# A change to a kernel

A Trainium2 kernel in Tile. Each change is traced through the code before it is run; then its result is given, and at the end why.

## The inputs

From the reference program:

~~~python
D_MODEL = 1024
BATCH = 1
SEQ = 256
DEPTH = 2
CHUNK = 64
N_META = 16
EPS = 1e-6
GLA_HEADS = 4
GLA_DV = D_MODEL // 2 // GLA_HEADS
GLA_DK = GLA_DV // 2
GLA_LOWRANK = 16
GLA_TAU = 16.0
FOX_DH = 64
FOX_HEADS = D_MODEL // 2 // FOX_DH
Q_BLOCK = 128
FORGET_BIAS_INIT = 4.0
D_FF = 128 * (-(-8 * D_MODEL // (3 * 128)))
CONV_W = 3
GLA_WIDTH = GLA_HEADS * GLA_DV
FOX_WIDTH = FOX_HEADS * FOX_DH
MIX_WIDTH = GLA_WIDTH + FOX_WIDTH
IN_SIZES = (GLA_HEADS * GLA_DK, GLA_HEADS * GLA_DK, GLA_WIDTH, GLA_WIDTH, GLA_LOWRANK,
            FOX_WIDTH, FOX_WIDTH, FOX_WIDTH, FOX_HEADS)
N_IN = sum(IN_SIZES)
DEPTH_2 = 1
ATTN_HEADS = 8
ATTN_KV_HEADS = 2
ATTN_HEAD_DIM = 64
Q_PER_KV = ATTN_HEADS // ATTN_KV_HEADS
WINDOW = 128
ATTN_BLOCK = WINDOW
ATTN_WIDTH = ATTN_HEADS * ATTN_HEAD_DIM
KV_WIDTH = ATTN_KV_HEADS * ATTN_HEAD_DIM
HGRN_HEADS = 4
HGRN_KEY_DIM = 128
HGRN_VAL_DIM = 128
HGRN_WIDTH = HGRN_HEADS * HGRN_VAL_DIM
HGRN_KEY_WIDTH = HGRN_HEADS * HGRN_KEY_DIM
def setup_inputs(seed=0):
    out = dict(first_inputs(seed))
    for name, value in second_inputs(seed + 1).items():
        if name != "x":
            out[name + "_2"] = value
    return out
def setup_inputs(seed=0):
    import zlib
    import numpy as np
    out = dict(_drawn_inputs(seed))
    spreads = {}
    factors = {'gla_norm': 2.797,
     'ln1_pre_2': 4.45,
     'ln1_post_2': 8.0,
     'ln2_post_2': 36.013,
     'attn_sinks_2': 21.648,
     'attn_out_norm_2': 5.398,
     'hgrn_lb_2': 8.0,
     'hgrn_out_norm_2': 8.0,
     'b_router_group_2': 3.673,
     'b_router_expert_2': 6.757}
    for name, (base, spread) in spreads.items():
        noise = np.random.default_rng([zlib.crc32(name.encode()), seed]).standard_normal(out[name].shape)
        drawn = base * np.exp(spread * noise) if base else spread * noise
        out[name] = __import__('jax').numpy.asarray(drawn.astype(out[name].dtype))
    for name, factor in factors.items():
        out[name] = (out[name] * factor).astype(out[name].dtype)
    return out
~~~

## The kernel

This version passes the check below. Parts that the changes do not touch are left out, as marked.

~~~python
from contextlib import ExitStack
import concourse.bass as bass
import concourse.tile as tile
from concourse import mybir
from concourse._compat import with_exitstack
F32 = mybir.dt.float32
F32R = mybir.dt.float32r
BF = mybir.dt.bfloat16
I32 = mybir.dt.int32
U32 = mybir.dt.uint32
AF = mybir.ActivationFunctionType
OP = mybir.AluOpType
AX = mybir.AxisListType
PSUM = bass.MemoryType.PSUM
# ... lines 15 to 19 left out
def kernel_body(ctx: ExitStack, tc: tile.TileContext, a: dict, out: bass.AP, dump=None):
# ... lines 21 to 37 left out
    def bank(tag, bufs, shape=(128, 512), dtype=F32):
# ... lines 39 to 43 left out
    def lg_bank(shape=(128, 512)):
        return bank("lg", 2, shape)
# ... lines 46 to 89 left out
    W = {"q": [], "next": 0, "tiles": {}, "from": {}}
# ... lines 91 to 96 left out
        W["tiles"][l, "sm"] = wsm
    def wsm_copy(l):
        wsm = W["tiles"][l, "sm"]
# ... lines 100 to 141 left out
        W["tiles"][key] = v
# ... lines 143 to 145 left out
        del W["tiles"][key]
# ... lines 147 to 159 left out
                srcs = [(slice(64 * j, 64 * j + 64), W["tiles"][2, "i", j][:, :, m * 64:(m + 1) * 64])
                        for j in range(2)]
                kk = 8
            elif key[1] == "o":
                kk, v = 8, W["tiles"][key]
# ... lines 165 to 168 left out
                v = W["tiles"][key]
# ... lines 170 to 335 left out
    v = W["tiles"][key][:, :, 0:128]
# ... lines 337 to 339 left out
    for k in range(8):
        tag = ("mm", "lg", "lg", "mm", "at", "at", "o0", "o1")[k]
# ... lines 342 to 364 left out
    def squares():
        for g in range(2):
# ... lines 367 to 369 left out
            dve.tensor_reduce(ac, sq.rearrange("p k t -> p t k"), axis=AX.X, op=OP.add)
        dve.tensor_tensor(acc, acc, ac, op=OP.add)
    identb = const.tile([128, 128], BF)
    before = const.tile([128, 128], BF)
# ... lines 374 to 397 left out
    def late_setup():
# ... lines 399 to 405 left out
        dve.tensor_scalar(identb, jp, 0.0, None, op0=OP.is_equal)
        dve.tensor_scalar(before, jp, 0.0, None, op0=OP.is_gt)
# ... lines 408 to 416 left out
    def later_setup():
# ... lines 418 to 439 left out
        act.activation(th, cols("c_2"), AF.Exp, scale=-1.0)
        act.activation(lt[:, 1:3], lt[:, 1:3], AF.Exp)
# ... lines 442 to 453 left out
    def ada_step(*at_):
# ... lines 455 to 460 left out
        w, s_ = W["tiles"][("ada", g, k)], silu_c[:, k:k + 1]
        for b, o in enumerate(ada_ps[g]):
            v = w[:, b * 512:(b + 1) * 512]
            if b < 2:
                if k == 0:
                    dve.tensor_scalar(o, v, s_, None, op0=OP.mult)
                else:
                    dve.scalar_tensor_tensor(o, v, s_, o, op0=OP.mult, op1=OP.add)
            elif k == 0:
                act.activation(o, v, AF.Copy, scale=s_)
            else:
                t = slots.tile([128, 512], F32, name="adat", tag=("osq", "gob")[b - 2], bufs=b - 1)
                act.activation(t, v, AF.Copy, scale=s_)
# ... lines 474 to 481 left out
    def ada_end(g):
        m = ada_ps[g, "m"]
        pt = at_bank((128, 4, 128))
        for s_ in range(4):
            pe.transpose(pt[:, s_], m[:, s_ * 128:(s_ + 1) * 128], ident)
# ... lines 487 to 531 left out
    for l in range(2):
# ... lines 533 to 535 left out
        def fox_v():
            while "B" not in qkv:
                yield
            qkv["fvt"] = token_major("fvt", qkv["fv"], lg_bank)
            yield
        def fox():
            fvt, fvm = qkv["fvt"]
            o_t = [bank("o%d" % i, 1, (128, 8, 64)) for i in range(2)]
            den = [slots.tile([128, 8], F32, name="den", tag="den%d" % i, bufs=1) for i in range(3)]
            obs = [None] * 3
            st = {}
            def logits(j, i):
                nk = 144 + 128 * i
                t0 = 16 + 128 * i
                assert "cb" in qkv
                lgs = [lg_bank((128, nk)) for _ in range(2)]
                for p in range(2):
                    pe.matmul(lgs[p], nsel[:, 2 * j + p, :], cb[:, 0:nk], start=True, stop=False)
                    pe.matmul(lgs[p][:, t0:t0 + 128], identb, cmask, start=False, stop=False)
                for p in range(2):
                    r = slice(64 * p, 64 * p + 64)
                    pe.matmul(lgs[p], qkv["fq"][j][r, t0:t0 + 128], qkv["fk"][j][r, 0:nk], start=False, stop=True)
                for p in range(2):
                    h = 2 * j + p
                    lg = lgs[p]
                    mx = sm((128, 1), "mx", 4)
                    dve.tensor_reduce(mx, lg, axis=AX.X, op=OP.max, negate=True)
                    e = slot("tmp", 8, name="e")
                    act.activation(e[:, :nk], lg, AF.Exp, bias=mx, accum_out=den[i][:, h:h + 1])
                    st[h, i] = e
# ... lines 566 to 587 left out
            def norm(i):
# ... lines 589 to 593 left out
                dve.tensor_reduce(f[:n, 0], sq[:n].rearrange("p (a b) -> p a b", a=8), axis=AX.X, op=OP.add)
                dve.reciprocal(f[:n, 1], den[i][:n])
# ... lines 596 to 606 left out
            def meta1():
                lgs.extend(lg_bank((16, 4, 16)) for _ in range(2))
                for h in range(8):
                    r = slice(64 * (h % 2), 64 * (h % 2) + 64)
                    lg = lgs[h % 2][:, h // 2]
                    pe.matmul(lg, nsel[:, h, :16], cb[:, 0:16], start=True, stop=False)
                    pe.matmul(lg, identb[:16, :16], cmask[:16, :16], start=False, stop=False)
                    pe.matmul(lg, qkv["fq"][h // 2][r, 0:16], qkv["fk"][h // 2][r, 0:16], start=False, stop=True)
# ... lines 615 to 617 left out
                for p in range(2):
                    dve.tensor_reduce(mx[:, p], lgs[p], axis=AX.X, op=OP.max)
                    dve.tensor_tensor(ev[:, p], lgs[p], mx[:, p, :, None].to_broadcast([16, 4, 16]), op=OP.subtract)
                act.activation(e, e, AF.Exp)
                dve.tensor_reduce(den[2][:16], e, axis=AX.X, op=OP.add)
# ... lines 623 to 630 left out
            def meta3(pm):
                o_t[2] = lg_bank((16, 8, 64))
                for h in range(8):
                    pe.matmul(o_t[2][:, h], pm[:, h], fvm[:, h * 64:h * 64 + 64], start=True, stop=True)
            todo = [(j, i) for j in range(4) for i in (0, 1)]
# ... lines 636 to 648 left out
            for s in range(len(todo) + 8):
                if 2 <= s < len(todo) + 2:
                    pv(*todo[s - 2])
                if 1 <= s <= len(todo):
                    turn(*todo[s - 1])
                if s < len(todo):
                    logits(*todo[s])
                if s == len(todo):
                    live.append(meta())
                if s == len(todo) + 1:
                    nf[0] = norm(0)
                if s == len(todo) + 2:
                    nf[1] = norm(1)
                if s == len(todo) + 4:
                    norm2(0, *nf[0])
                if s == len(todo) + 5:
                    norm2(1, *nf[1])
                if s >= len(todo) + 6:
                    while obs[2] is None:
                        yield
                    if s == len(todo) + 6:
                        yield
                    for c in (0, 1) if s == len(todo) + 6 else (2, 3):
# ... lines 672 to 682 left out
        def gla_k():
# ... lines 684 to 686 left out
            for p in range(2):
# ... lines 688 to 692 left out
                act.activation(dB[p], dB[p], AF.Exp, scale=1.0 / 16)
                act.activation(dec[:, p], Bc[p][:, 79:272:64], AF.Exp, scale=1.0 / 16)
# ... lines 695 to 741 left out
        def gla_o():
# ... lines 743 to 746 left out
            for par in range(2):
# ... lines 748 to 767 left out
                dve.tensor_reduce(f[:, 0, 0:4], sq.rearrange("p (a b) -> p a b", a=4), axis=AX.X, op=OP.add)
                dve.tensor_reduce(f[:16, 0, 4:6], sqm.rearrange("p (a b) -> p a b", a=2), axis=AX.X, op=OP.add)
# ... lines 770 to 800 left out
        def log_gates():
# ... lines 802 to 804 left out
            act.activation(zz[:, 2], gates, AF.Identity, bias=bfor[:, l:l + 1])
# ... lines 806 to 809 left out
            for p, pz in enumerate(pzs):
                act.activation(zz[:, p], pz, AF.Identity, bias=col("b_alpha", l * 2 + p))
            act.activation(ez, zz, AF.Abs)
            yield
            act.activation(ez, ez, AF.Exp, scale=-1.0)
            yield
            act.activation(ez, ez, AF.Ln, bias=1.0)
# ... lines 817 to 859 left out
        for n, _ in IN_TILES:
            for half in range(2):
                tick()
                po = mm_bank() if u > (0 if l else 1) else lg_bank((128, NT))
# ... lines 864 to 918 left out
        for j, half in OUT_ORDER:
# ... lines 920 to 925 left out
            for h in range(2):
                m = 2 * j + h
                if half == 0:
                    pos[m] = bank("o%d" % h, 1, (128, NN)) if j == 2 else (mm_bank if j == 1 else lg_bank)((128, NN))
# ... lines 930 to 940 left out
        def conv_1(po, c, st):
# ... lines 942 to 947 left out
            act.activation(t, hs[:, D0:NN], AF.Identity, bias=conv_bias(l, c), scale=conv_col(l, 2, c))
# ... lines 949 to 972 left out
        for j in range(11):
            for t in range(2):
                for half in range(2):
                    tick()
                    u = 4 * j + 2 * t + half
                    po = (mm_bank if u > 1 else lg_bank)((128, NN))
# ... lines 979 to 1022 left out
        def down_2(m, xh, xl, g, n, src, sq):
            dve.scalar_tensor_tensor(xl[:, :n], src, g, xh[:, :n].bitcast(F32), op0=OP.mult, op1=OP.subtract)
            if m:
                for s_, ac in zip(sq, (acc, acc2)):
                    dve.tensor_tensor(ac[:, :NO], ac[:, :NO], s_[:, :NO], op=OP.add)
            if l:
                pool.tensor_tensor(src, src, col("final_norm", m).to_broadcast([128, 256]), op=OP.mult)
        for j in range(4):
            pos = [(lg_bank if j % 2 else mm_bank)((128, NO)) for _ in range(2)]
# ... lines 1032 to 1051 left out
    po0 = lg_bank((128, 258))
# ... lines 1053 to 1088 left out
    alibi = sh[4][:, 0:1024].bitcast(BF).rearrange("p (a b) -> p a b", a=8)
# ... lines 1090 to 1097 left out
    def setup2():
# ... lines 1099 to 1114 left out
        for g in range(4):
            for h in (2 * g, 2 * g + 1):
                dve.scalar_tensor_tensor(alibi[:, h], dist, -(2.0 ** -(h + 1)), bad, op0=OP.mult, op1=OP.add)
# ... lines 1118 to 1136 left out
            act.activation(arow[:, 4 * q:4 * q + 4], pt, AF.Copy)
            yield
        for q in range(2):
            for i in range(2):
                pt = at_bank((128, 4, 128))
                for c in range(4):
                    pe.transpose(pt[:, c], hT[:, 4 * q + c, 16 + i * 128:144 + i * 128], ident)
                xt[q, i] = pt
            for i in range(2):
                act.activation(xv[:, i, 4 * q:4 * q + 4], xt[q, i], AF.Copy, scale=rr[:, i:i + 1])
            yield
        pt = at_bank((128, 64))
        for k in range(8):
            pe.matmul(pt, mod(3)[:, k:k + 1].to_broadcast([128, 128]), wr[:, k], start=k == 0, stop=k == 7)
        dve.tensor_tensor(lrow, pt, br, op=OP.add)
        dve.tensor_tensor(wrg, wr, gains[:, 2, :, None].to_broadcast([128, 8, 64]), op=OP.mult)
        yield
    H = {}
    def gates():
        F = H["F"]
        B, LF, EB, EMB = [q4(n) for n in ("hb", "lf", "eb", "emb")]
        H["EB"], H["kd"] = EB, EMB
        halves = (slice(0, 2), slice(2, 4))
        for s_ in halves:
            act.activation(LF[:, s_], F[:, s_], AF.Ln)
        yield
        for s_ in halves:
            dve.tensor_tensor_scan(B[:, s_].rearrange("p a b -> p (a b)"), reset32,
                                   LF[:, s_].rearrange("p a b -> p (a b)"), 0.0, op0=OP.mult, op1=OP.add)
        yield
        for s_ in halves:
            bv = B[:, s_].rearrange("p a (c s) -> p (a c) s", c=8)
            dve.tensor_tensor(LF[:, s_].rearrange("p a (c s) -> p (a c) s", c=8),
                              bv[:, :, 31:32].to_broadcast([128, 16, 32]), bv, op=OP.subtract)
        yield
        for s_ in halves:
            act.activation(LF[:, s_], LF[:, s_], AF.Exp)
            dve.tensor_scalar(F[:, s_], F[:, s_], -1.0, 1.0, op0=OP.mult, op1=OP.add)
        yield
        for s_ in halves:
            act.activation(EMB[:, s_], B[:, s_], AF.Exp, scale=-1.0)
            pool.tensor_tensor(LF[:, s_], F[:, s_], LF[:, s_], op=OP.mult)
        yield
        for s_ in halves:
            act.activation(EB[:, s_], B[:, s_], AF.Exp)
            dve.tensor_tensor(EMB[:, s_], F[:, s_], EMB[:, s_], op=OP.mult)
        dec = H["dec"] = c1("dec", 1, (4, 8))
        act.activation(dec, B[:, :, 31:256:32], AF.Exp)
        yield
        yield
        ket = H["ket"] = [q4("ke%d" % e).rearrange("p (i h) (b k) -> p i (h b) k", i=2, b=2) for e in range(2)]
        for i in range(2):
            pt = at_bank((128, 4, 128))
            for h in range(4):
                pe.transpose(pt[:, h], LF[:, h, i * 128:(i + 1) * 128], ident)
            act.activation(ket[0][:, i], pt, AF.Copy, scale=par[:, 0:1])
            dve.tensor_scalar(ket[1][:, i], pt, par[:, 1:2], None, op0=OP.mult)
            yield
    def scores():
        qd, kd = H["Q"], H["kd"]
        pa = at_bank((128, 2, 4, 32))
        for i in range(2):
            for h in range(4):
                for g in range(4):
                    c = slice(128 * i + 32 * g, 128 * i + 32 * g + 32)
                    pe.matmul(pa[32 * g:32 * g + 32, i, h], kd[:, h, c], qd[:, h, c], start=True, stop=True)
        for g in range(4):
            q = slice(32 * g, 32 * g + 32)
            dve.tensor_tensor(aBD[q, :, :, q], pa[q], c32[q, None, None, :].to_broadcast([32, 2, 4, 32]), op=OP.mult)
        H["scores"] = 1
        yield
    def head(h):
        ih = H.pop(("ih", h))
        pt = at_bank((128, 2, 128))
        for i in range(2):
            pe.transpose(pt[:, i], ih[:, i * 128:(i + 1) * 128], ident)
        vt = sh[5][:, 1024 + 256 * h:1280 + 256 * h].rearrange("p (i d) -> p i d", i=2)
        act.activation(vt, pt, AF.Copy)
        yield
        yield
# ... lines 1217 to 1223 stand in the diff
        act.activation(S[:, 0], pu[0][:, 0], AF.Copy)
        for c in range(1, 7):
            dve.scalar_tensor_tensor(S[:, c], S[:, c - 1], H["dec"][:, h, c:c + 1], pu[(c % 4) // 2][:, 2 * (c // 4) + c % 2], op0=OP.mult,
                                     op1=OP.add)
        yield
        while "swa" not in H:
            yield
        if h == 0:
            H["o"] = [bank("o%d" % i, 1, (128, 4, 128)) for i in range(2)]
        ho, qd = H["o"], H["Q"]
        for i in range(2):
            pe.matmul(ho[i][:, h], aBD[:, i, h], vt[:, i], start=True, stop=False, skip_group_check=True)
            for g in range(4):
                c = 4 * i + g
                if c:
                    pe.matmul(ho[i][32 * g:32 * g + 32, h], qd[:, h, 32 * c:32 * c + 32], S[:, c - 1],
                              start=False, stop=g == 3, skip_group_check=True)
        if h == 3:
            live.append(hgrn_norm())
    mix2 = [None] * 8
    def hgrn_norm():
        for r in SHARED[:3] + SHARED[5:6]:
            stream_load(r)
        hob, fs = [], []
        for i in range(2):
            sq = c1("sq", 2, (512,), F32)
            act.activation(sq, H["o"][i].rearrange("p a b -> p (a b)"), AF.Square)
            f = sm((128, 2, 4), "hf")
            dve.tensor_reduce(f[:, 0], sq.rearrange("p (a b) -> p a b", a=4), axis=AX.X, op=OP.add)
            dve.tensor_scalar(f[:, 0], f[:, 0], 1.0 / 128, EPS, op0=OP.mult, op1=OP.add)
            pool.tensor_tensor(f[:, 1], f[:, 0], nhalf[:, :4], op=OP.pow)
            fs.append(f)
        yield
        yield
        for i in range(2):
            ob = w2k("hob").rearrange("p (a b) -> p a b", a=4)
            dve.tensor_tensor(ob, H["o"][i], fs[i][:, 1, :, None].to_broadcast([128, 4, 128]), op=OP.mult)
            hob.append(ob)
        yield
        for h in range(4):
            while ("g", h, "done") not in H:
                yield
            pt = at_bank((128, 256))
            for i in range(2):
                pe.transpose(pt[:, i * 128:(i + 1) * 128], hob[i][:, h], ident)
            t = sh[7][:, 1024 + h % 2 * 256:1280 + h % 2 * 256]
            dve.tensor_tensor(t, pt, H["G"][:, h], op=OP.mult)
            mh, ml = xslot("xh"), xslot("xl")
            g = hgain[:, h:h + 1]
            act.activation(mh[:, A2], t, AF.Copy, scale=g)
            dve.scalar_tensor_tensor(ml[:, A2], t, g, mh[:, A2].bitcast(F32), op0=OP.mult, op1=OP.subtract)
            mix2[4 + h] = (mh, ml)
            if h == 3:
                stream_load(SHARED[7])
            if h % 2:
                yield
    def swa():
        kT, sv = H["kT"], H["sv"]
        po = [bank("o%d" % i, 1, (128, 8, 64)) for i in range(2)]
        den = [sm((128, 8), "sden%d" % i, 1) for i in range(2)]
        nms = [sm((128, 4, 2), "snm%d" % i, 1) for i in range(2)]
        ons = [w2k("on").rearrange("p (a b) -> p a b", a=8) for i in range(2)]
        fs = [sm((128, 4), "sf%d" % i, 1) for i in range(2)]
# ... lines 1287 to 1306 stand in the diff
            n = i + 1
            pt = at_bank((128, 2, n, 128))
            for g in range(2):
                for b in range(n):
                    pe.transpose(pt[:, g, b], e[:, g, b * 128:(b + 1) * 128], ident)
            pT = sh[3][:, 1024 + j % 2 * 512:1536 + j % 2 * 512]
            pT = pT[:, 0:256 * n].rearrange("p (g b q) -> p g b q", g=2, b=n)
            if i:
                dve.tensor_copy(pT[:, 0], pt[:, 0])
                act.activation(pT[:, 1], pt[:, 1], AF.Copy)
            else:
                dve.tensor_copy(pT, pt)
            st[i, j] = pT
        def pv(i, j):
            pT = st.pop((i, j))
            for g in range(2):
                for b in range(i + 1):
                    pe.matmul(po[i][:, 4 * g + j], pT[:, g, b], sv[:, b, 64 * g:64 * g + 64], start=b == 0, stop=b == i)
        def norm(i, s_):
            f = fs[i]
            if s_ == 0:
                es = sm((128, 8), "ses")
                ev = es.rearrange("p (g j) -> p j g", g=2)
                dve.tensor_tensor(ev, nms[i], sink[:, 0].rearrange("p (g j) -> p j g", g=2), op=OP.add)
                act.activation(es, es, AF.Exp)
                dve.tensor_tensor(den[i], den[i], es, op=OP.add)
                dve.reciprocal(den[i], den[i])
            elif s_ == 1:
                dve.tensor_tensor(ons[i], po[i], den[i][:, :, None].to_broadcast([128, 8, 64]), op=OP.mult)
                sq = c1("sq", 2, (512,), F32)
                act.activation(sq, ons[i].rearrange("p a b -> p (a b)"), AF.Square, accum_out=f[:, 0:1])
                dve.tensor_scalar(f[:, 1:2], f[:, 0:1], 1.0 / 512, EPS, op0=OP.mult, op1=OP.add)
                pool.tensor_tensor(f[:, 2:3], f[:, 1:2], nhalf[:, :1], op=OP.pow)
            else:
                act.activation(ons[i], ons[i], AF.Copy, scale=f[:, 2:3])
        todo = [(i, j) for i in range(2) for j in range(4)]
        n = len(todo)
# ... lines 1344 to 1353 stand in the diff
            if s_ == n + 3:
                H["swa"] = 1
            yield
        H["on"] = [o.rearrange("p a b -> p (a b)") for o in ons]
        stream_load(SHARED[3]), stream_load(SHARED[4])
        swa_out(0)
        yield
    def swa_out(c):
        pt = at_bank((128, 256))
        for i in range(2):
            pe.transpose(pt[:, i * 128:(i + 1) * 128], H["on"][i][:, c * 128:(c + 1) * 128], ident)
        if c < 1:
            mh, ml = [c1("mx", 2, (256,), F32R) for _ in range(2)]
        else:
            mh, ml = xslot("xh"), xslot("xl")
        g = col("attn_out_norm_2", c)
        act.activation(mh[:, A2], pt, AF.Copy, scale=g)
        dve.scalar_tensor_tensor(ml[:, A2], pt, g, mh[:, A2].bitcast(F32), op0=OP.mult, op1=OP.subtract)
        mix2[c] = (mh, ml)
    rb = {}
    def silu2(th, t, dst, kind, h):
        dve.scalar_tensor_tensor(dst, th[:, A2], 1.0, t[:, A2], op0=OP.add, op1=OP.mult)
        if kind == "h":
            dve.scalar_tensor_tensor(dst, dst, 0.5, H["EB"][:, h], op0=OP.mult, op1=OP.mult)
        H[kind, h, "done"] = 1
        if (kind, h) == ("g", 3):
            stream_load(SHARED[6])
    def proj_out(kind, h, po):
        t = ct()
        b = t[:, B2]
        if kind == "q":
            dve.scalar_tensor_tensor(t, po[:, :257], 0.125, rb["rbc"][:, :257], op0=OP.mult, op1=OP.mult)
        else:
            dve.tensor_tensor(t, po[:, :257], rb["rbc"][:, :257], op=OP.mult)
        if kind == "f":
            if "F" not in H:
                H["F"] = q4("f")
            F = H["F"][:, h]
            act.activation(F, t[:, A2], AF.Sigmoid, bias=b)
            at(1, lambda: dve.tensor_scalar(F, F, lt[:, 4, h:h + 1], lt[:, 3, h:h + 1], op0=OP.mult, op1=OP.add))
            if h == 3:
                at(1, lambda: live.append(gates()))
        elif kind in ("h", "g"):
            if h == 0:
                H["Q" if kind == "h" else "G"] = q4("q") if kind == "h" else sh[7][:, 0:1024].rearrange("p (a b) -> p a b", a=4)
            act.activation(t[:, A2], t[:, A2], AF.Identity, bias=b)
            th = ct()
            act.activation(th[:, A2], t[:, A2], AF.Tanh, scale=0.5)
            at(1, silu2, th, t, H["Q" if kind == "h" else "G"][:, h], kind, h)
            if (kind, h) == ("h", 3):
                at(2, lambda: live.append(scores()))
        else:
            if kind == "q":
                o = sh[4][:, 1024 + 256 * h:1280 + 256 * h]
            else:
                o = ct()[:, :256] if kind == "v" else sh[7][:, 1792:2048] if kind == "k" else pj()
            act.activation(o, t[:, A2], AF.Identity, bias=b)
            if kind == "k":
                H["kT"] = o
            elif kind == "v":
                at(1, values, o)
            elif kind == "q":
                H.setdefault("qT", []).append(o)
                if h == 3:
                    at(1, lambda: live.append(swa()))
            else:
                H["ih", h] = o
                at(1, lambda: live.append(head(h)))
    def values(vT):
        pt = at_bank((128, 2, 128))
        for i in range(2):
            pe.transpose(pt[:, i], vT[:, i * 128:(i + 1) * 128], ident)
        H["sv"] = sh[7][:, 1536:1792].rearrange("p (a b) -> p a b", a=2)
        act.activation(H["sv"], pt, AF.Copy)
    live.append(setup2())
    units = [("f", h) for h in range(4)] + [("k", 0), ("v", 0)] + [(n, h) for n in "qhig" for h in range(4)]
    for u, (kind, h) in enumerate(units):
        if u == 0:
            at(2, proj_out, kind, h, po0, first=True)
            continue
        tick()
        po = (lg_bank if u < 2 else mm_bank)((128, 258))
# ... lines 1436 to 1443 left out
        at(1, proj_out, kind, h, po, first=u != 1)
        pump()
    tick()
    while "on" not in H:
        pump()
        tick()
    pm = [[f((128, 512)) for _ in range(2)] for f in (mm_bank, lg_bank)]
# ... lines 1451 to 1487 left out
    def mean_sq(i, d, c, src):
        sq = c1("sq", 2, (512,)).rearrange("p (a b) -> p a b", a=4)
        act.activation(sq, src, AF.Square, accum_out=ss[:, i, c + d:c + d + 1])
# ... lines 1491 to 1623 left out
    def gather(p, q, tag="g"):
# ... lines 1625 to 1628 left out
        for c in range(4):
# ... lines 1630 to 1633 left out
            else:
                act.activation(XG[p][:, k], pg[:, c], AF.Identity, bias=bb, scale=g)
    def places(p):
# ... lines 1637 to 1647 left out
        for s in range(n):
            r = slice(m * s, m * s + m)
            dve.tensor_reduce(WS[p][r], pt[r, 256 + 2 * s:258 + 2 * s], axis=AX.X, op=OP.add)
# ... lines 1651 to 1660 left out
                                  W["tiles"][3, n, GROUPS[p][s]][:, k], start=k == 0, stop=k == 7,
# ... lines 1662 to 1685 left out
                    pe.matmul(pd[r], hm[:, f, r], W["tiles"][3, "down", GROUPS[p][s]][:, f, c0:c1], start=f == 0,
                              stop=f == 1, skip_group_check=True)
# ... lines 1688 to 1742 left out
    def ranks(step):
        sq_ = [128, NV, NV]
        cmp = t3.tile(sq_, F32, name="cmp", tag="yh" if step else "yl", bufs=1) if step < 2 else W["cmp"]
        if step == 0:
            dve.tensor_tensor(cmp, key[:, None, :].to_broadcast(sq_), key[:, :, None].to_broadcast(sq_), op=OP.is_gt)
            dve.tensor_reduce(rank, cmp, axis=AX.X, op=OP.add)
# ... lines 1749 to 1753 left out
        else:
            order = c3("key", 1, (32,))[:, 0:NV]
            dve.tensor_reduce(order, cmp, axis=AX.X, op=OP.add)
            dve.tensor_copy(W["order"], order)
    act.activation(gx, gx, AF.Exp)
    act.activation(wt[:, 1], wt[:, 1], AF.Exp)
# ... lines 1760 to 1766 left out
    dve.tensor_reduce(wt[:, 0], gx, axis=AX.X, op=OP.add)
# ... lines 1768 to 1782 left out
    def by_rank():
# ... lines 1784 to 1786 left out
        for src, o in ((proc[:, None, None, :].to_broadcast([128, 2, 2, 32]), pi),
                       (pos[:, None].to_broadcast([128, 2, 2, 32]), pv)):
            dve.tensor_tensor(t4, oh, src, op=OP.mult)
            dve.tensor_reduce(o, t4, axis=AX.X, op=OP.add)
# ... lines 1791 to 1800 left out
        dve.tensor_reduce(mx, t4[:, 0], axis=AX.XY, op=OP.max)
        return mx
    over = c3("over", 1, (1,), I32)
    def most_over(mx):
        pt = b3("g", 1, (128,))
        pe.transpose(pt[0:1, :], mx, ident)
        dve.tensor_reduce(over[0:1], pt[0:1, :], axis=AX.X, op=OP.max)
    def dense():
# ... lines 1809 to 1814 left out
        for i in range(2):
            h2T = t3.tile([128, 8, 128], F32, name="h2T", tag="xg%d" % (1 - LAST % 2), bufs=1)
            for k in range(8):
# ... lines 1818 to 1821 left out
                act.activation(h2T[:, k], pz, AF.Identity, bias=mod(3)[:, k:k + 1], scale=gains[:, 2, k:k + 1])
# ... lines 1823 to 1852 left out
    def last_sq(i, d):
        if "fin" not in W:
            W["fin"], W["res"] = [raw_tile(*R1).rearrange("p (d m) -> p d m", d=4) for _ in range(2)]
        act.activation(W["fin"][:, 2 * i + d], y[i][d], AF.Square, accum_out=ss[:, i, d:d + 1])
# ... lines 1857 to 1931 left out
~~~

## The check

Each version is built for the chip and then run in the instruction-level simulator with its race detector on. The run must end, and the outputs must be finite and agree with the reference within bounds. A version can fail by a data race, a semaphore race, a deadlock, NaN or inf, wrong values, a read of memory that it has not written, or a refusal by the build. The simulator fills memory that was never written with NaN and refuses most reads of bytes that still belong to an earlier tile. Tile gives a tile its slot at its first write; tiles of one tag take their slots in the order in which the code first writes them, while other ready work may be reordered; a deadlock over slots is found when the kernel is built.

## Change 1, to the kernel above

~~~diff
--- before.py
+++ after.py
@@ -1217,7 +1217,7 @@
         while "scores" not in H:
             yield
         pu = [lg_bank((128, 4, 128)) for _ in range(2)]
-        for c in range(7):
+        for c in (0, 2, 1, 3, 4, 6, 5):
             i, r = c // 4, slice(64 * ((c % 4) // 2), 64 * ((c % 4) // 2) + 64)
             pe.matmul(pu[(c % 4) // 2][:, 2 * i + c % 2], H["ket"][c % 2][r, i, h], vt[r, i], start=True, stop=True)
         S = q4("S%d" % h).rearrange("p a b -> p (a b)")[:, :896].rearrange("p (c b) -> p c b", c=7)
@@ -1287,20 +1287,18 @@
         st = {}
         def logits(i, j):
             nk = 128 * (i + 1)
-            lg = [lg_bank((128, nk)) for g in range(2)]
+            lg = lg_bank((128, 2, nk))
             nm = nms[i][:, j]
             for g in range(2):
-                pe.matmul(lg[g], identb, alibi[:, 4 * g + j, 256 - nk:256], start=True, stop=False)
-            for g in range(2):
                 r = slice(64 * g, 64 * g + 64)
-                pe.matmul(lg[g], H["qT"][j][r, i * 128:(i + 1) * 128], kT[r, 0:nk], start=False, stop=True)
-            for g in range(2):
-                dve.tensor_reduce(nm[:, g:g + 1], lg[g], axis=AX.X, op=OP.max, negate=True)
+                pe.matmul(lg[:, g], identb, alibi[:, 4 * g + j, 256 - nk:256], start=True, stop=False)
+                pe.matmul(lg[:, g], H["qT"][j][r, i * 128:(i + 1) * 128], kT[r, 0:nk], start=False, stop=True)
+            dve.tensor_reduce(nm, lg, axis=AX.X, op=OP.max, negate=True)
             dve.tensor_tensor(nm, nm, sink[:, 1, j:8:4], op=OP.min)
             e = sh[3][:, j % 2 * 512:j % 2 * 512 + 512].rearrange("p (a b) -> p a b", a=2)
             for g in range(2):
                 h = 4 * g + j
-                act.activation(e[:, g, :nk], lg[g], AF.Exp, bias=nm[:, g:g + 1], accum_out=den[i][:, h:h + 1])
+                act.activation(e[:, g, :nk], lg[:, g], AF.Exp, bias=nm[:, g:g + 1], accum_out=den[i][:, h:h + 1])
             st[i, j] = e
         def turn(i, j):
             e = st[i, j]
@@ -1344,10 +1342,10 @@
         for s_ in range(n + 5):
             if 2 <= s_ < n + 2:
                 pv(*todo[s_ - 2])
+            if s_ < n:
+                logits(*todo[s_])
             if 1 <= s_ <= n:
                 turn(*todo[s_ - 1])
-            if s_ < n:
-                logits(*todo[s_])
             for i, base in enumerate((6, n + 2)):
                 if 0 <= s_ - base < 3:
                     norm(i, s_ - base)
~~~

### Trace

**Step 1. The hunks.**
- Hunk 1, in `head`: the loop over `c` changes from `range(7)` to `(0, 2, 1, 3, 4, 6, 5)`. It touches the two `pu` banks (tag `lg`) and reads `H["ket"]` and `vt`.
- Hunk 2, in `swa.logits`: two `lg` banks of shape (128, nk) become one of shape (128, 2, nk). The matmuls are regrouped per `g`, the two reduces become one, and the Exp reads `lg[:, g]`.
- Hunk 3, in the `swa` loop: `logits(s_)` is now emitted before `turn(s_-1)`. It touches `e` and `pT` in `sh[3]`, `st`, and the tags `lg` and `at`.

**Step 2. Hunk 1: does the new order still write every column once?** The line is `pu[(c % 4) // 2][:, 2 * i + c % 2]` with `i = c // 4`.
- c=0: pu[0] column 0, rows 0:64.
- c=2: pu[1] column 0, rows 64:128.
- c=1: pu[0] column 1. c=3: pu[1] column 1.
- c=4: i=1, pu[0] column 2.
- c=6: pu[1] column 2, rows 64:128.
- c=5: pu[0] column 3.

All seven values occur once. The reads `pu[(c % 4) // 2][:, 2 * (c // 4) + c % 2]` for c=1..6, and `pu[0][:, 0]`, find the same places.

**Step 3. Hunk 1: row tiles and flags.** Neighbouring matmuls now sit on different row halves and may run together. The Trainium skill's PSUM page warns that writes from different row tiles into one bank at the same time collide. Here rows 0:64 go only to pu[0] and rows 64:128 only to pu[1], which are two live tiles in two banks. Each matmul is a whole group with `start=True`; clearing the bank's bits leaves the data of earlier columns, and nothing accumulates on them later. The place is sound.

**Step 4. Hunk 2: size and shapes.** For i=0, nk=128, so the tile is 2·128·4 = 1024 bytes. For i=1, nk=256, so it is 2·256·4 = 2048 bytes, exactly one bank. Each matmul writes nk ≤ 256 columns within it. The moving operand `alibi[:, 4 * g + j, 256 - nk:256]` is [128, nk], and `kT[r, 0:nk]` is [64, nk]. Both match `lg[:, g]`. The operands and their dtypes are those of the removed lines.

The reduce takes (128, 2, nk) along X into `nm = nms[i][:, j]`, which is (128, 2) because `nms` is (128, 4, 2). Column g receives the negated maximum of `lg[:, g]`, as the two reduces gave. It has one PSUM input and an SBUF output, which VectorE may have. The following `min` with `sink[:, 1, j:8:4]` (columns j and j+4) and the Exp bias `nm[:, g:g + 1]` keep their meaning.

**Step 5. Hunk 2: two groups in one bank.** Does the second `start=True` spoil the first group? The order for one call is:
1. identity into `lg[:, 0]`, start.
2. qT·kT with rows 0:64 into `lg[:, 0]`, stop.
3. identity into `lg[:, 1]`, start.
4. qT·kT with rows 64:128 into `lg[:, 1]`, stop.

Matmul 3 clears the bits of the whole bank, but group 0 has had its last add by then, and data is not cleared. Matmul 4 finds the bits of its own columns set by matmul 3 and adds. Had the old grouping (both identities first) been kept in one bank, matmul 2 would have overwritten the bias; the diff regroups for this.

Could the scheduler move 3 ahead of 2 when `kT` or `qT` is late? Both write one tile in one bank, and same-bank TensorE pairs within a tensor keep queue order, so 1, 2, 3, 4 stands.

**Step 6. Hunk 2: row tiles within one bank.** Matmul 2 uses rows 0:64, matmul 4 rows 64:128, and now they share a bank. This is the dangerous pattern: queue order is not enough across row tiles. Can 2 and 4 be in the array together? Between them stands matmul 3, whose stationary operand `identb` is [128, 128] and takes all four row groups. It shares rows 0:64 with matmul 2 and rows 64:128 with matmul 4. The tensor-engine page says matmuls start and complete in program order, and that concurrency comes from tiles on distinct row groups. Neither neighbouring pair is disjoint: 2 cannot run beside 3, nor 3 beside 4. With matmul 3 streaming nk columns between, 2 and 4 have no shared time. A checker that compared all pairs by row position alone would object; the printed code does not show how it judges, and this is the remaining risk.

From one call to the next the bank changes (two `lg` slots), and when a slot returns, the reduce and Exp reads lie between its old and new writes. The printed code of `meta1` also puts identity matmuls on rows from 0 and a score matmul at rows 64:128 into `lgs[1]`, but with other tile sizes, so it is no proof.

**Step 7. Engines on the bank.** DVE reads the whole tile, then ACT reads each half. The Exp needs `nm`, which follows the reduce, so ACT comes after DVE by data. The matmuls precede the reduce by data. No two engines meet on the bank.

**Step 8. Hunk 3: the `e` buffer.** `e` sits at `j % 2 * 512`. At s_=1: `logits(0,1)` writes 512:1024, then `turn(0,0)` reads 0:512. At s_=4: `logits(1,0)` writes slot 0, whose last reader `turn(0,2)` was emitted at s_=3; `turn(0,3)` then reads slot 1. At s_=7: `logits(1,3)` writes slot 1, last read by `turn(1,1)` at s_=6. At s_=8 only `turn(1,3)` runs. No value is overwritten before its reader is emitted, and `st[s_-1]` is always set one trip earlier.

`pT` at s_-1 overwrites the slot that `pv(s_-3)` read; that was emitted at the preceding trip. Unchanged in effect.

**Step 9. Hunk 3: slots and cycles.** `logits(s_)` needs one `lg` slot, that of s_-2, freed by its Exp. That Exp waits for `turn(s_-4)`, emitted earlier. `turn(s_-1)` waits for Exp(s_-1), earlier than `logits(s_)`. All waits point backwards in code order. `head` takes two `lg` slots, but writes and reads `pu` in one stretch without a yield before it waits on `"swa"`, so it never holds them while `swa` is suspended on it.

`norm(0, ...)` starts at s_=6, after `logits(0,3)` at 3 and `pv(0,3)` at 5. `norm(1, ...)` starts at 10, after `pv(1,3)` at 9. Both hold.

**Step 10. Weighing.** Indices, flags, slots and orders all close. The riskiest new access is the write of matmul 4 from rows 64:128 into the bank that rows 0:64 wrote. It closes by the full-height `pe.matmul(lg[:, g], identb, ...)` placed between them. A bank conflict report would be the first failure if that separation were not credited. The forecast is a pass.

Verdict before the run: it passes the check (chance of passing: 73 in 100).

### Result

The version failed with a data race.

~~~text
PsumBankConflict: PSUM bank conflict (core 0): PE WRITE(lg_9584) and the earlier PE WRITE(lg_9584) both use PSUM bank 5, partitions 0-31, and nothing orders them: the earlier instruction is PE instruction #5815 and engine PE is only synchronized with PE instructions through #5776. PSUM collision: two Tensor Engine matmuls from different row tiles (stationary operands at SBUF partitions 0 and 64, tiling mode 64x128) write the same PSUM bank quadrant (partitions 0-127 and 0-127) without ordering. The PE array runs different row tiles of one tiling mode concurrently; on trn2 this is NRT error 1004 (PSUM_COLLISION) at 4 or more fp32 columns per matmul and silently wrong sums at 1-2 columns.
Prior Instruction I-9586 :  PE Matmult out=[dt.float32@lg_9584_set:[[256, 128], [1, 128]]] in=[dt.float32@raw_9081_set+1792:[[2048, 64], [1, 128]], dt.float32@raw_9078_set+1024:[[2048, 64], [1, 128]]] start_tensor_calc=False stop_tensor_calc=True tile_size=(64, 128) tile_position=(0, 0) 
Current Instruction I-9588 :  PE Matmult out=[dt.float32@lg_9584_set+128:[[256, 128], [1, 128]]] in=[dt.float32@raw_9081_set+132864:[[2048, 64], [1, 128]], dt.float32@raw_9078_set+132096:[[2048, 64], [1, 128]]] start_tensor_calc=False stop_tensor_calc=True tile_size=(64, 128) tile_position=(64, 0)  update:S[PE_49]+=16
~~~

## Trying a fix

The message names two score matmuls of one `logits` call, I-9586 at offset 0 and I-9588 at offset 128 of `lg_9584`. Their row stride of 256 means i=0, nk=128. The stationary operands start at partitions 0 and 64 (mode 64x128), and both write bank 5. The change's `lg = lg_bank((128, 2, nk))` set this off; formerly each row half had its own bank. The `identb` matmul between them gives no completion wait: PE is synchronized only through #5776, before #5815. Step 6 dismissed this wrongly. A repair can make the second half wait for the first. Reducing `lg[:, 0]` before `lg[:, 1]` is written does so and keeps one bank. `fox.logits`, `meta1` and `pu` keep each row half in its own bank.

~~~diff
--- before.py
+++ after.py
@@ -1294,5 +1294,5 @@
                 pe.matmul(lg[:, g], identb, alibi[:, 4 * g + j, 256 - nk:256], start=True, stop=False)
                 pe.matmul(lg[:, g], H["qT"][j][r, i * 128:(i + 1) * 128], kT[r, 0:nk], start=False, stop=True)
-            dve.tensor_reduce(nm, lg, axis=AX.X, op=OP.max, negate=True)
+                dve.tensor_reduce(nm[:, g:g + 1], lg[:, g], axis=AX.X, op=OP.max, negate=True)
             dve.tensor_tensor(nm, nm, sink[:, 1, j:8:4], op=OP.min)
             e = sh[3][:, j % 2 * 512:j % 2 * 512 + 512].rearrange("p (a b) -> p a b", a=2)
~~~

The first reduce waits for I-9586. Tile serializes two engines on one bank of a tensor, even at disjoint columns, so the second `identb` matmul waits for that reduce and I-9588 follows in PE order. Values stay as they were, with one `lg` slot per call and one more reduce. The waits point backwards, so no slot cycle appears. The remaining risks are that bank dependency and a fault in the reordered loop that the stop concealed. Chance of passing: 85 in 100.

The patched version passed the check.

The run confirms that the reduce of `lg[:, 0]`, placed between the two halves, supplies the missing order; the patched version was not run on a chip. This cures the fault and keeps the shared bank and hunks 1 and 3. It gives up the single merged reduce, and PE can no longer write the second half before DVE has read the first. The printed code shows no other place to mend. A wait was not the only possible repair: a separate bank for each row half, as before the change, would also have removed the conflict.

## Why change 1 failed

The deciding rule is in the message and on the Trainium skill's PSUM page: different row tiles may not access one bank at the same time, and software must synchronise them. Before the change, `lg = [lg_bank((128, nk)) for g in range(2)]` protected these lines by giving each row tile its own bank.

Two row tiles of one tiling mode that write one bank quadrant at the same time collide on a chip, by the PSUM page's measurement. The run, which was in the simulator, shows that the race detector does not take the full-height matmul between them as order; it does not show that the two writes overlap on a chip.

The trace in hindsight. Step 6 went wrong. It found the exact pair and then closed it with "2 cannot run beside 3, nor 3 beside 4". That derived an order for PSUM writes from shared row groups and from matmuls starting and completing in program order. The tensor-engine page uses program order to justify one semaphore increment on the last tile, while letting row tiles run about 4 ns apart. Matmuls that start and complete in program order can therefore still overlap in time, so that order alone does not keep two writes apart. In the failing version the printed lines contain no wait between the two writes.

The code itself gave the hint. The removed lines, the fox `lgs[p]` and `meta1`'s `lgs[h % 2]` each keep score matmuls from rows 0:64 and rows 64:128 in separate banks. Step 6 was right that `meta1` does not prove the mix safe, but it passed over the separation that its score matmuls show. Step 3 had applied the rule correctly to `pu`, and the patched version keeps that loop order. The verdict in step 10 rested on step 6, so its statement that the orders all close was wrong too.

To carry over. When a change merges PSUM tiles, list the stationary operand's start partition for every matmul into the merged bank. Two row tiles of one tiling mode that write the same quadrant of that bank need a wait or an explicit drain between their writes, or separate banks, and an intervening full-height matmul was not accepted as order here.
